# A change to a kernel

A Trainium2 kernel in raw Bass. Each change is traced through the code before it is run; then its result is given, and at the end why.

## The inputs

From the reference program:

~~~python
D_MODEL = 1024
BATCH = 1
SEQ = 512
DEPTH = 1
CHUNK = 64
Q_BLOCK = 128
N_HEADS = 8
QK_NOPE_DIM = 64
QK_ROPE_DIM = 32
V_HEAD_DIM = 64
Q_LORA_RANK = 512
KV_LORA_RANK = 256
MLA_WIDTH = N_HEADS * V_HEAD_DIM
ROPE_THETA = 10000.0
POOL_WINDOWS = (2, 4, 8, 16)
N_POOL_GROUPS = len(POOL_WINDOWS)
POOL_WIDTH = D_MODEL // 2
POOL_GROUP_DIM = POOL_WIDTH // N_POOL_GROUPS
MIX_WIDTH = MLA_WIDTH + POOL_WIDTH
IN_COLS = Q_LORA_RANK + KV_LORA_RANK + QK_ROPE_DIM + POOL_WIDTH
D_FF = 2816
LN_EPS = 1e-5
RMS_EPS = 1e-6
N_SUBLAYERS = 3
ALPHA = (2.0 * DEPTH) ** 0.25
BETA = (8.0 * DEPTH) ** -0.25
kernel_name = "hybrid_mla_multiscale_pool_macaron_deepnorm_adaln"
_drawn_inputs = setup_inputs
def setup_inputs(seed: int = 0) -> dict:
    key = jax.random.key(seed)
    ks = jax.random.split(key, 24)
    f32 = jnp.float32
    def nrm(k, shape, scale):
        return jax.random.normal(k, shape, f32) * scale
    x = jax.random.normal(ks[0], (BATCH, SEQ, D_MODEL), f32)
    c = jax.random.normal(ks[1], (BATCH, D_MODEL), f32)
    offsets = jax.random.randint(ks[2], (BATCH, 1), 0, 1024, dtype=jnp.int32)
    positions = offsets + jnp.arange(SEQ, dtype=jnp.int32)[None, :]
    return {
        'x': x,
        'c': c,
        'positions': positions,
        'ln_in_g': 1.0 + nrm(ks[3], (D_MODEL,), 0.02),
        'ln_in_b': nrm(ks[4], (D_MODEL,), 0.02),
        'w_ada': nrm(ks[5], (DEPTH, D_MODEL, N_SUBLAYERS * 3 * D_MODEL), 0.5 * D_MODEL ** -0.5),
        'b_ada': nrm(ks[6], (DEPTH, N_SUBLAYERS * 3 * D_MODEL), 0.02),
        'ffn1_w_in': nrm(ks[7], (DEPTH, D_MODEL, 2 * D_FF), D_MODEL ** -0.5),
        'ffn1_w_out': nrm(ks[8], (DEPTH, D_FF, D_MODEL), BETA * D_FF ** -0.5),
        'w_in': nrm(ks[9], (DEPTH, D_MODEL, IN_COLS), D_MODEL ** -0.5),
        'q_norm_g': 1.0 + nrm(ks[10], (DEPTH, Q_LORA_RANK), 0.02),
        'kv_norm_g': 1.0 + nrm(ks[11], (DEPTH, KV_LORA_RANK), 0.02),
        'w_uq': nrm(ks[12], (DEPTH, Q_LORA_RANK, N_HEADS * (QK_NOPE_DIM + QK_ROPE_DIM)), Q_LORA_RANK ** -0.5),
        'w_ukv': nrm(ks[13], (DEPTH, KV_LORA_RANK, N_HEADS * (QK_NOPE_DIM + V_HEAD_DIM)), KV_LORA_RANK ** -0.5),
        'pool_w': nrm(ks[14], (DEPTH, N_POOL_GROUPS, POOL_GROUP_DIM, POOL_GROUP_DIM), POOL_GROUP_DIM ** -0.5),
        'pool_b': nrm(ks[15], (DEPTH, N_POOL_GROUPS, POOL_GROUP_DIM), 0.02),
        'pool_scale': 1.0 + nrm(ks[16], (DEPTH, POOL_WIDTH), 0.02),
        'w_out': nrm(ks[17], (DEPTH, MIX_WIDTH, D_MODEL), BETA * MIX_WIDTH ** -0.5),
        'ffn2_w_in': nrm(ks[18], (DEPTH, D_MODEL, 2 * D_FF), D_MODEL ** -0.5),
        'ffn2_w_out': nrm(ks[19], (DEPTH, D_FF, D_MODEL), BETA * D_FF ** -0.5),
        'post_ln_g': 1.0 + nrm(ks[20], (DEPTH, N_SUBLAYERS, D_MODEL), 0.02),
        'post_ln_b': nrm(ks[21], (DEPTH, N_SUBLAYERS, D_MODEL), 0.02),
    }
def setup_inputs(seed=0):
    import zlib
    import numpy as np
    out = dict(_drawn_inputs(seed))
    spreads = {}
    factors = {'ln_in_g': 3.003,
     'ln_in_b': 2.864,
     'b_ada': 5.94,
     'q_norm_g': 8.0,
     'kv_norm_g': 8.0,
     'w_uq': 5.049,
     'pool_b': 8.0,
     'pool_scale': 8.0}
    for name, (base, spread) in spreads.items():
        noise = np.random.default_rng([zlib.crc32(name.encode()), seed]).standard_normal(out[name].shape)
        drawn = base * np.exp(spread * noise) if base else spread * noise
        out[name] = __import__('jax').numpy.asarray(drawn.astype(out[name].dtype))
    for name, factor in factors.items():
        out[name] = (out[name] * factor).astype(out[name].dtype)
    return out
~~~

## The kernel

This version passes the check below. Parts that the changes do not touch are left out, as marked.

~~~python
import math
from contextlib import ExitStack
import numpy as np
import concourse.bass as bass
from concourse import mybir
P = 128
TOK = 512
D = 1024
KD = D // P
D_FF = 2816
FT = D_FF // P
HEADS, NOPE, ROPE, VDIM = 8, 64, 32, 64
QR, KVR = 512, 256
KQ, KKV = QR // P, KVR // P
WINDOWS = (2, 4, 8, 16)
# ... lines 16 to 19 left out
ALPHA = 2.0 ** 0.25
LN_EPS, RMS_EPS = 1e-5, 1e-6
SUM_EPS = LN_EPS / ALPHA ** 2
# ... lines 23 to 26 left out
LEAD = 3
# ... lines 28 to 36 left out
DOWN = DPM * KD
# ... lines 38 to 43 left out
MX = F1_DOWN + DOWN
U_KNOPE = MX + N_PROJ
# ... lines 46 to 48 left out
F2 = MX + MIX
F2_DOWN = F2 + UP
UNITS = F2_DOWN + DOWN
S_UQ0 = U_UQ
FILL = ["q2", "q3", "q4", "q5", "p0", "p1", "q6", "q7", "p2", "p3"]
FILL_STEP = [3 * i // 2 for i in range(2 * len(FILL))]
# ... lines 55 to 61 stand in the diff
STEPS = HEADS * (TOK // P)
LAST_K = FT - 8 * (DPM - 1)
C_LNG = 0
C_LNB = C_LNG + 4 * KD
C_BADA = C_LNB + 4 * KD
# ... lines 67 to 71 left out
C_SIGN = C_FREQ + 1
C_RCNT = C_SIGN + 1
C_ID = C_RCNT + PADW
COLS = C_ID + P
# ... lines 76 to 78 left out
POOLED = [sum(d + 1 + 3 for d in range(g + 1)) for g in range(NPG)]
# ... lines 80 to 142 left out
def build(nc, xT, wunits, ada_w, c_rows, pos_rows, cols_dram, pool_w, outT):
    F32, F32R, BF16, I32 = (mybir.dt.float32, mybir.dt.float32r, mybir.dt.bfloat16, mybir.dt.int32)
    ALU, ACT, AX = mybir.AluOpType, mybir.ActivationFunctionType, mybir.AxisListType
    ADD, SUB, MUL = ALU.add, ALU.subtract, ALU.mult
    with ExitStack() as ctx:
        def sb(name, shape, dt=F32, where=ctx):
            return where.enter_context(nc.sbuf_tensor(name, shape, dt))
        def sem(name):
            return ctx.enter_context(nc.semaphore(name))
        cols = sb("cols", [P, COLS])
# ... lines 153 to 170 left out
        y0 = sb("y0", [P, TOK])
        tmp = sb("tmp", [P, TOK])
        rstd = sb("rstd", [P, TOK])
        shift = sb("shift", [P, TOK])
# ... lines 175 to 189 left out
        ident = cols[:, C_ID:C_ID + P]
# ... lines 191 to 239 left out
        pos_i = shift[:].bitcast(I32)
        ang, turns, k1, k2, r1, r2, r3 = (s_sum[:], q_sum[:], tmp[:], rstd[:], sq[:, 0, :],
                                          sq[:, 1, :], y0[:])
        bank = [ctx.enter_context(nc.psum_tensor(f"bank{b}", [P, TOK], F32)) for b in range(8)]
        Y0 = 4
        MEAN, SQR = (6, 6, 2, 6), (7, 7, 3, 7)
        S_BANK, T_BANK, PV_BANK, FILL_BANK = (0, 1), (2, 3), 4, (5, 6, 7)
        POOL_BANK = (7, 6, 4, 7)
        SHIFT_BANK = FILL_BANK[FILL.index("p0") % 3]
        OUT_BANK = [FILL_BANK[(len(FILL) + m) % 3] for m in range(3)] + [0, 1, 4]
# ... lines 250 to 255 stand in the diff
        def open_h(p, k):
            if p == 1:
                return h_hi[:, k, :], h_lo[:, k, :]
# ... lines 259 to 292 left out
        s_st = [None] + [sem(f"stats_done{p}") for p in range(1, 4)]
        s_rq = [None] + [sem(f"root_act{p}") for p in range(1, 4)]
        s_rv = [None] + [sem(f"root_dve{p}") for p in range(1, 4)]
        s_nx = [None] + [sem(f"normal_steps{p}") for p in range(1, 4)]
        s_hf = [sem(f"h_full{p}") for p in range(4)]
        s_hh = [sem(f"h_hi_done{p}") for p in range(4)]
# ... lines 299 to 323 left out
        s_win = sem("window_sums")
        s_ph, s_pl = sem("pool_hi"), sem("pool_lo")
        s_s, s_mask, s_max = sem("scores_done"), sem("scores_masked"), sem("row_max_done")
        s_exp = sem("exp_done")
# ... lines 328 to 333 stand in the diff
        T_KN = N_PROJ
        T_V = T_KN + HEADS // 2
        T_Q = T_V + QB
        T_END = T_Q + 2
# ... lines 338 to 340 left out
        def emptied(eng, t):
            if "a" in BY[t]:
                eng.wait_ge(s_eva, sum(EVA[:t + 1]))
            if "d" in BY[t]:
                eng.wait_ge(s_evd, sum(EVD[:t + 1]))
        def group_ready(eng, t):
            if t < T_V:
                at = (s_grp, t - T_KN + 1) if t < T_V - 1 else (s_used, U_KNOPE + 1)
            elif t < T_Q:
# ... lines 350 to 371 left out
        def _(sp):
            sp.dma_start(cols[:], cols_dram).then_inc(s_cols, 16)
# ... lines 374 to 377 left out
            sp.dma_start(c_act[:], c_rows).then_inc(s_c, 16)
            def unit(n):
                slot, width = n % RAWS, unit_width(n)
                if n >= RAWS:
                    sp.wait_ge(s_lo, n - RAWS + 1)
# ... lines 383 to 385 left out
                sp.dma_start(dst, source(n, wunits)).then_inc(s_raw[slot], 16)
            def ada(a):
                if a >= 2:
                    sp.wait_ge(s_adadone, ADA_FIRST + a - 1)
                sp.dma_start(ada_ring[:, a % 2, :], ada_w[ADA_FIRST + a]).then_inc(s_ada[a % 2], 16)
            for k in range(KD):
                if k < RAWS:
                    unit(k)
                for i, t in enumerate((KD + k, k)):
                    a = 2 * k + i
                    if a >= FIRST_RING:
                        sp.wait_ge(s_adadone, a - FIRST_RING + 1)
                    sp.dma_start(ada_first[:, a % FIRST_RING, :], ada_w[t])\
# ... lines 399 to 403 left out
            sp.dma_start(pos_i, pos_rows).then_inc(s_pos, 16)
# ... lines 405 to 411 left out
            for n in range(split_next(F1, EARLY + RING_TILES - 3) + RAWS + 1, MX + RAWS + LEAD):
                unit(n)
            sp.wait_ge(s_adadone, ADA)
            sp.wait_ge(s_used, MX)
            sp.dma_start(poolw[:], pool_w).then_inc(s_poolw, 16)
            for n in range(MX + RAWS + LEAD, MX + N_PROJ + RAWS + LEAD):
                unit(n)
            sp.wait_ge(s_krp, 3)
            sp.wait_ge(s_used, MX + N_PROJ)
            for r in (NOPE, NOPE + ROPE):
                sp.dma_start(K[r:r + ROPE, :, :],
# ... lines 423 to 433 stand in the diff
        def _(pe):
            mm = nc.tensor.matmul
            def mm3(out, lhs, rhs, first, last):
                (lh, ll), (rh, rl) = lhs, rhs
                mm(out, lh, rh, start=first, stop=False)
                mm(out, lh, rl, start=False, stop=False)
                return mm(out, ll, rh, start=False, stop=last)
# ... lines 441 to 444 left out
            def whole_unit(n, out, p=0):
                for k in range(KD):
                    if p and n in (MX + OPEN, F2 + OPEN):
# ... lines 448 to 450 left out
            def up(base, f, t):
                for j in range(2):
# ... lines 453 to 456 left out
                    elif j == 0 and t == 3:
                        pe.wait_ge(s_un[2], OPEN)
                    elif j == 0 and t == 4:
                        pe.wait_ge(s_prod[f], 1)
                    elif j == 1 and t == 2:
                        pe.wait_ge(s_wc, 2)
                    whole_unit(n, bank[up_bank(f, t) + j][:], 2 if f else 0)
            def transpose_x(k):
                if k >= 2:
                    pe.wait_ge(s_tfree, k - 1)
                for t in range(QB):
                    last = nc.tensor.transpose(bank[6 + k % 2][:, t * P:(t + 1) * P],
                                               x_tok[:, t, k * P:(k + 1) * P], ident)
                last.then_inc(s_tp, 1)
            def early_units():
# ... lines 472 to 483 left out
                for k in range(KD - 1):
# ... lines 485 to 496 left out
                    pe.wait_ge(s_hh[0], k + 1)
# ... lines 498 to 505 left out
            def shift_mean(p):
                pe.wait_ge(s_e[p], 1)
                mm(bank[MEAN[p]][:], ones_t[:], x[:, 0, :], start=True, stop=True).then_inc(s_cm[p], 1)
# ... lines 509 to 512 left out
            def stats_mean(p):
                pe.wait_ge(s_e[p], KD)
                mm(bank[MEAN[p]][:], ones_d[:], x[:, KD - 1, :], start=False, stop=True).then_inc(s_st[p], 1)
            def stats_square(p):
                pe.wait_ge(s_sq[p], KD)
                mm(bank[SQR[p]][:], ones_d[:], sq[:, (KD - 1) % 2, :], start=False, stop=True)\
                    .then_inc(s_st[p], 1)
# ... lines 520 to 537 left out
            def opening(p, base):
                if p == 2:
                    pe.wait_ge(s_e[2], SPLIT_TILES)
                for j in range(OPEN):
                    pe.wait_ge(s_lo, base + j + 1)
                    for k in range(KD):
                        if j == 0:
# ... lines 545 to 549 left out
                            elif k == 4:
                                stats_square(p)
                            elif k == KD - 1:
# ... lines 553 to 572 left out
                            stats_begin(p)
                        last = mm3(y, w(n, kk * P), rhs(k), k == 0,
                                   j == per - 1 and kk == k_last - 1)
                    last.then_inc(s_used, 1)
# ... lines 577 to 582 stand in the diff
                    for t in range(EARLY // 2, FT):
                        up(base, f, t)
                else:
                    opening(p, base)
                    for t in range(OPEN // 2, FT):
                        up(base, f, t)
                def ready(k):
                    if k % 8 == 0 and k < 16:
                        return s_al[f], k + 8
# ... lines 592 to 598 stand in the diff
                if g == 0:
                    pe.wait_ge(s_poolw, 16)
                    pe.wait_ge(s_full, KKV + KQ)
                if g == NPG - 1:
                    pe.wait_ge(s_ps, 1)
                pe.wait_ge(s_win, POOLED[g])
                mm(bank[POOL_BANK[g]][:], poolw[:, g * P:(g + 1) * P], u[:, g, PADW:], start=True, stop=True)\
                    .then_inc(s_pg, 1)
            opening(1, MX)
            for t in range(OPEN, N_PROJ):
                pe.wait_ge(s_lo, MX + t + 1)
# ... lines 610 to 613 left out
                whole_unit(MX + t, bank[mix_bank(t)][:], 1)
                if t == 5:
                    pe.wait_ge(s_un[1], OPEN)
                    pe.wait_ge(s_msum, 1)
                    mm(bank[6][:], ones_t[:], s_sum[:], start=True, stop=True).then_inc(s_mst, 1)
                if t == 8:
                    pe.wait_ge(s_msum, KQ)
                    mm(bank[7][:], ones_t[:], q_sum[:], start=True, stop=True).then_inc(s_mst, 1)
# ... lines 622 to 733 left out
            for step in range(STEPS + QB):
# ... lines 735 to 738 left out
                if step == SHIFT_STEP:
                    pe.wait_ge(s_pr, 1)
                    mm(bank[SHIFT_BANK][:], ones_t[:], x[:, 0, :], start=True, stop=True).then_inc(s_cm[2], 1)
                if 0 <= step - 3 < STEPS:
                    transpose_probs(step - 3)
                if step in FILL_STEP:
                    fill(*divmod(FILL_STEP.index(step), 2))
# ... lines 746 to 755 left out
        def act_hi(act, n):
# ... lines 757 to 760 left out
            nc.scalar.activation(parts(n, 0, width)[0], raw[:, slot, 0:width], ACT.Copy)\
                .then_inc(s_hi, 1)
        def dve_lo(dve, n):
# ... lines 764 to 766 left out
            nc.vector.tensor_tensor(lo, raw[:, slot, 0:width], hi.bitcast(F32), SUB).then_inc(s_lo, 1)
        @block.scalar
        def _(act):
            fn = nc.scalar.activation
            def root(p, mean_at, split=None):
                act.wait_ge(s_st[p], mean_at)
                fn(tmp[:], bank[MEAN[p]][:], ACT.Square).then_inc(s_rq[p], 1)
                fn(shift[:], bank[MEAN[p]][:], ACT.Copy).then_inc(s_mc, 1)
                if split is not None:
                    act_hi(act, split)
                act.wait_ge(s_rv[p], 1)
# ... lines 778 to 783 stand in the diff
            def h_split(p, base):
                for m in range(KD):
                    act.wait_ge(s_nx[p], m + 1)
                    if m >= 2:
                        act.wait_ge(s_hl[p], m - 1)
                    fn(act_t[:, m % 2, :], x[:, m, :], ACT.Identity, scale=G[:, p, m:m + 1],
                       bias=B[:, p, m:m + 1]).then_inc(s_hf[p], 1)
                    act.wait_ge(s_hf[p], m + 1)
                    fn(norm_h(p, m)[0], act_t[:, m % 2, :], ACT.Copy).then_inc(s_hh[p], 1)
                    if m == 1:
                        act.wait_ge(s_r, p)
                        fn(s_sum[0:4, :], bank[SUM_BANK[p]][0:4, :], ACT.Copy).then_inc(s_rc, 1)
                    if m == 2:
                        act_hi(act, base + 1 + LEAD)
                    if m == 5:
                        act_hi(act, base + 2 + LEAD)
            def plain_high(p, m):
# ... lines 801 to 804 left out
                fn(open_h(p, m)[0], x[:, m, :], ACT.Identity, scale=G[:, p, m:m + 1]).then_inc(s_uh[p], 1)
            def square(p, m):
                if m == 0:
                    return
                if m == 1:
                    act.wait_ge(s_e[2] if p == 2 else s_xs[p], 1)
                    fn(q_sum[:], x[:, 0, :], ACT.Square).then_inc(s_sq[p], 1)
# ... lines 812 to 814 left out
                fn(sq[:, m % 2, :], x[:, m, :], ACT.Square).then_inc(s_sq[p], 1)
            def rope_tables():
# ... lines 817 to 819 left out
                fn(rope_t[64:96, :], rope_t[64:96, :], ACT.Sin, scale=-1.0,
                   bias=halfpi[64:96, :]).then_inc(s_ropet, 1)
                fn(rope_t[96:128, :], r1[96:128, :], ACT.Sin,
                   scale=cols[96:128, C_SIGN:C_SIGN + 1]).then_inc(s_ropet, 1)
            def up(base, f, a_hi):
                for t in range(FT + 1):
                    if t < FT and split_next(base, 2 * t) is not None and (f == 0 or t >= 2):
                        act_hi(act, split_next(base, 2 * t))
                    if t >= 1:
                        act.wait_ge(s_prod[f], t)
                        fn(a_hi[:, t - 1, :], act_t[:, (t - 1) % 2, :], ACT.Copy).then_inc(s_ah[f], 1)
# ... lines 831 to 834 left out
                    elif t < FT:
# ... lines 836 to 844 left out
            def ffn(base, f, p, a_hi):
                up(base, f, a_hi)
                for m in range(KD):
                    for j in range(DPM):
                        n = base + UP + DPM * m + j + LEAD
                        if j == DPM - 1 and m < KD - 1:
                            square(p, m)
                            if f == 0 and m == 1:
                                plain_high(p, 0)
                            if f == 0 and m >= 1:
# ... lines 855 to 865 stand in the diff
            def normal(t, i):
                fn(x_tok[:, t, i * TOK:(i + 1) * TOK], bank[TOKEN_BANK[i][t]][:], ACT.Identity,
                   scale=trstd[:, t:t + 1], bias=tshift[:, t:t + 1]).then_inc(s_xna, 1)
            def affine(k):
                act.wait_ge(s_tp, k + 1)
                fn(x[:, k, :], bank[6 + k % 2][:], ACT.Identity, scale=cols[:, C_LNG + k:C_LNG + k + 1],
                   bias=cols[:, C_LNB + k:C_LNB + k + 1]).then_inc(s_tfree, 1)
# ... lines 873 to 877 left out
            for k in range(KD):
# ... lines 879 to 882 left out
                fn(act_t[:, k % 2, :], x[:, k, :], ACT.Identity, scale=first_col[:, k, 0:1],
                   bias=first_col[:, k, 1:2]).then_inc(s_hf[0], 1)
                act.wait_ge(s_hf[0], k + 1)
                fn(h_hi[:, k, :], act_t[:, k % 2, :], ACT.Copy).then_inc(s_hh[0], 1)
# ... lines 887 to 894 left out
            h_split(1, MX)
            def opened(t, dst, sq_dst):
                act.wait_ge(s_un[1], t + 1)
                fn(sq_dst, dst, ACT.Square, bias=wb(MX + t))
                fn(dst, dst, ACT.Identity, bias=wb(MX + t)).then_inc(s_eva, 1)
            def latent(t, dst, sq_dst):
                act.wait_ge(s_used, MX + t + 1)
                fn(dst, bank[mix_bank(t)][:], ACT.Copy)
                fn(sq_dst, bank[mix_bank(t)][:], ACT.Square).then_inc(s_eva, 1)
                act_hi(act, MX + t + LEAD)
            def rms_root(which):
                act.wait_ge(s_mv, 4 * which + 1)
                fn(y0[:], var[:], ACT.Ln).then_inc(s_ma, 1)
                act.wait_ge(s_ma, 2 * which + 1)
                fn(y0[:], y0[:], ACT.Exp, scale=-0.5).then_inc(s_ma, 1)
# ... lines 910 to 917 left out
            for j in range(KKV):
                act.wait_ge(s_full, j + 1)
                fn(ckvn_hi[:, j, :], ckv[:, j, 0:TOK], ACT.Copy).then_inc(s_lh, 1)
# ... lines 921 to 925 left out
            for j in range(KQ):
                act.wait_ge(s_full, KKV + j + 1)
                fn(cqn_hi[:, j, :], cq[:, j, :], ACT.Copy).then_inc(s_lh, 1)
            act_hi(act, MX + 9 + LEAD)
            act_hi(act, MX + 10 + LEAD)
            for j in range(HEADS // 2):
                t = T_KN + j
                group_ready(act, t)
                fn(K[0:NOPE, 2 * j, :], bank[mix_bank(t)][0:NOPE, :], ACT.Copy).then_inc(s_eva, 1)
# ... lines 935 to 941 left out
            def pool_high(g):
                act.wait_ge(s_ps, g + 1)
                fn(h_hi[:, HEADS // 2 + g, :], act_t[:, g % 2, :], ACT.Copy).then_inc(s_ph, 1)
            pool_high(0)
            pool_high(1)
            for hd in range(2):
                t = T_Q + hd
                group_ready(act, t)
                fn(Q[0:NOPE, hd, :], bank[mix_bank(t)][0:NOPE, :], ACT.Copy).then_inc(s_eva, 1)
            act_hi(act, S_UQ0 + LEAD)
            for step in range(STEPS + 5):
# ... lines 953 to 959 left out
                if 0 <= step - 3 < STEPS:
# ... lines 961 to 964 left out
                    fn(PT[hd % 2][:, 0:i + 1, i * P:(i + 1) * P],
                       bank[T_BANK[(step - 3) % 2]][:, 0:(i + 1) * P].rearrange("p (j n) -> p j n", n=P), ACT.Copy)\
                        .then_inc(s_te, 1)
                if step % 6 == 0 and step < 36:
                    act_hi(act, S_FILL + step // 6 + LEAD)
                if step in (4, 6):
                    pool_high(step // 2)
                if AFFINE_STEP <= step < AFFINE_STEP + KD:
                    m = step - AFFINE_STEP
                    fn(x[:, m, :], x[:, m, :], ACT.Identity, scale=cols[:, C_LNG + KD + m:C_LNG + KD + m + 1],
                       bias=cols[:, C_LNB + KD + m:C_LNB + KD + m + 1]).then_inc(s_res[1], 1)
                if step - 1 in FILL_STEP[1::2]:
                    gi = FILL_STEP[1::2].index(step - 1)
                    if FILL[gi][0] == "q":
                        hd = int(FILL[gi][1])
                        fill_ready(act, gi)
                        fn(Q[0:NOPE, hd % QRING, :], bank[FILL_BANK[gi % 3]][0:NOPE, :], ACT.Copy).then_inc(s_qn, 1)
                if step >= 8 and step % QB == 0:
# ... lines 983 to 985 left out
                    fn(h_hi[r0:r0 + VDIM, hd // 2, :], bank[PV_BANK][r0:r0 + VDIM, :], ACT.Copy).then_inc(s_mh, 1)
            act_hi(act, S_A + 1 + LEAD)
            for m in range(KD):
                if m >= SPLIT_TILES:
                    act_hi(act, S_OUT + m - SPLIT_TILES + LEAD)
                if m == KD - 1:
                    preload(4, ACT.Ln)
                plain_high(2, m)
                square(2, m)
            root(2, 1, F2 + LEAD)
# ... lines 996 to 1005 stand in the diff
        def _(dve):
            tt, ts, stt, cp = (nc.vector.tensor_tensor, nc.vector.tensor_scalar,
                               nc.vector.scalar_tensor_tensor, nc.vector.tensor_copy)
            junk_ring = var[:].bitcast(BF16)
            junks = [var[:].bitcast(BF16), tmp[:].bitcast(BF16)]
            def ada(slot_ap, loaded, t, prev_done, junk=junk_ring):
# ... lines 1012 to 1014 left out
                stt(junk, slot_ap, 1.0, c_act[:], MUL, MUL, accum_out=mod[:, t:t + 1])\
# ... lines 1016 to 1023 left out
            def c8(c):
                return cols[:, c:c + KD]
            def add_bias(a, b):
                col(tt(modb[:, a:b], mod[:, a:b], cols[:, C_BADA + a:C_BADA + b], ADD))
            def derive_in(s):
                sh, sc = 3 * KD * s, 3 * KD * s + KD
                add_bias(sh, sh + 2 * KD)
                col(ts(scale1[:, s, :], modb[:, sc:sc + KD], 1.0, None, ADD))
                col(tt(G[:, s, :], scale1[:, s, :], c8(C_LNG + s * KD), MUL))
                col(tt(B0[:, s, :], scale1[:, s, :], c8(C_LNB + s * KD), MUL))
                col(tt(B[:, s, :], B0[:, s, :], modb[:, sh:sh + KD], ADD))
            def derive_gb(p):
                for i, c in enumerate((G, B)):
                    col(cp(gb[:, p - 1, :, i], c[:, p, :]))
                col(tt(gb[:, p - 1, :, 2], G[:, p, :], gb[:, p - 1, :, 0].bitcast(F32), SUB))
                tt(gb[:, p - 1, :, 3], B[:, p, :], gb[:, p - 1, :, 1].bitcast(F32), SUB).then_inc(s_gb, 1)
            def derive_gate(s):
                g = 3 * KD * s + 2 * KD
                add_bias(g, g + KD)
                col(ts(gate[:, s, :], modb[:, g:g + KD], (1.0 if s == 1 else 0.5) / ALPHA, None, MUL))
            def root(p, both_at, split=None):
                dve.wait_ge(s_st[p], both_at)
                dve.wait_ge(s_rq[p], 1)
                stt(var[:], bank[SQR[p]][:], SUM_EPS, tmp[:], ADD, SUB).then_inc(s_rv[p], 1)
                if split is not None:
                    dve_lo(dve, split)
                dve.wait_ge(s_mc, p)
                for m in range(3):
                    centre(p, m, shift)
                dve.wait_ge(s_rq[p], 3)
                tt(tmp[:], y0[:], y0[:], MUL).then_inc(s_rv[p], 1)
                dve.wait_ge(s_rv[p], 2)
# ... lines 1056 to 1061 stand in the diff
                dve.wait_ge(s_rv[p], 4)
                for m in range(KD):
                    if m >= 3:
                        centre(p, m, bank[MEAN[p]])
                    dve.wait_ge(s_cen[p], m + 1)
                    tt(x[:, m, :], x[:, m, :], bank[SQR[p]][:], MUL).then_inc(s_nx[p], 1)
                    if base is not None and m == 3:
                        dve_lo(dve, base + 1 + LEAD)
                    if base is not None and m == KD - 1:
                        dve_lo(dve, base + 2 + LEAD)
            def plain_low(p, m):
                dve.wait_ge(s_uh[p], m + 1)
                hi, lo = open_h(p, m)
                stt(lo, x[:, m, :], G[:, p, m:m + 1], hi.bitcast(F32), MUL, SUB).then_inc(s_ul[p], 1)
# ... lines 1076 to 1079 left out
            def residual(p, m, ready_at):
# ... lines 1081 to 1083 left out
                if m == 1:
                    dve.wait_ge(s_cm[p], 1)
                    cp(shift[:], bank[MEAN[p]][:]).then_inc(s_cc[p], 1)
                if m >= 1:
                    dve.wait_ge(s_xs[p], m + 1)
                stt(x[:, m, :], y_bank(p, m)[:], gate[:, p - 1, m:m + 1], x[:, m, :], MUL, ADD)\
                    .then_inc(s_e[p], 1)
            def product(base, f, t):
                dve.wait_ge(s_silu[f], t + 1)
                if f == 1 and t < OPEN // 2:
                    dve.wait_ge(s_un[2], 2 * t + 2)
                    stt(act_t[:, t, :], open_gu[t][1], wb(base + 2 * t + 1), act_t[:, t, :], ADD, MUL)\
# ... lines 1096 to 1145 left out
            def ffn(base, f, p):
# ... lines 1147 to 1150 left out
                for t in range(early, FT + 1):
                    for j in range(2):
                        if t < FT and (f == 0 or 2 * t + j >= LEAD):
# ... lines 1154 to 1166 left out
                for m in range(KD):
                    for j in range(DPM):
                        n = base + UP + DPM * m + j + LEAD
# ... lines 1170 to 1180 left out
                        derive_in(2)
                        derive_gb(2)
                        derive_gate(2)
                residual(p, KD - 1, (s_used, base + UP + DPM * KD))
# ... lines 1185 to 1192 stand in the diff
                    nc.vector.bn_stats(bn6[:, t, i, :], bank[TOKEN_BANK[i][t]][:]).then_inc(s_bn, 1)
            for t in range(QB):
                dve.wait_ge(s_bn, (BN_PARTS - 1) * QB + t + 1)
                nc.vector.bn_aggr(meanvar[:, t, :], bn6[:, t, :, :]).then_inc(s_bn, 1)
# ... lines 1197 to 1202 left out
            rt(ts(tvar[:], meanvar[:, :, 1], LN_EPS, None, ADD))
            rt(ts(ttmp[:].bitcast(I32), tvar[:].bitcast(I32), 1, None, ALU.logical_shift_right))
            rt(ts(trstd[:].bitcast(I32), ttmp[:].bitcast(I32), -1.0, float(ROOT_MAGIC), MUL, ADD))
            for i in range(ROOT_NEWTON):
                rt(tt(ttmp[:], trstd[:], trstd[:], MUL))
                rt(stt(ttmp[:], ttmp[:], -0.5, tvar[:], MUL, MUL))
                rt(stt(trstd[:], ttmp[:], 1.5, trstd[:], ADD, MUL))
            rt(stt(tshift[:], meanvar[:, :, 0], -1.0, trstd[:], MUL, MUL))
            assert nroot[0] == ROOT_STEPS
            dve.wait_ge(s_cact, 1)
            def first_low(k):
                dve.wait_ge(s_hh[0], k + 1)
                tt(h_lo[:, k, :], act_t[:, k % 2, :], h_hi[:, k, :].bitcast(F32), SUB).then_inc(s_hl[0], 1)
            dve.wait_ge(s_bp, 2)
            for k in range(KD):
                for i in range(2):
# ... lines 1219 to 1222 left out
                    stt(junks[a % 2], ada_first[:, a % FIRST_RING, :], 1.0, c_act[:], MUL, MUL,
                        accum_out=mod_pair[:, k, i:i + 1]).then_inc(s_adadone, 1)
                dve.wait_ge(s_adadone, 2 * k + 2)
                tt(first_col[:, k, :], mod_pair[:, k, :], bias_pair[:, k, :], ADD).then_inc(s_fc, 1)
# ... lines 1227 to 1238 left out
            def rms_newton(which, src, scale):
                dve.wait_ge(s_mst, which + 1)
                b = 4 * which
                ts(var[:], src, scale, RMS_EPS, MUL, ADD).then_inc(s_mv, 1)
                dve.wait_ge(s_ma, 2 * which + 2)
                tt(tmp[:], y0[:], y0[:], MUL).then_inc(s_mv, 1)
                dve.wait_ge(s_mv, b + 2)
                stt(tmp[:], tmp[:], -0.5, var[:], MUL, MUL).then_inc(s_mv, 1)
                dve.wait_ge(s_mv, b + 3)
                stt(src, tmp[:], 1.5, y0[:], ADD, MUL).then_inc(s_mv, 1)
                dve.wait_ge(s_mv, b + 4)
            def u_out(g):
                dve.wait_ge(s_used, MX + 3 + KQ + g + 1)
                cp(u[:, g, PADW:], bank[mix_bank(3 + KQ + g)][:]).then_inc(s_evd, 1)
            def opened(t, dst, rows=slice(0, P)):
                dve.wait_ge(s_used, MX + t + 1)
# ... lines 1255 to 1257 left out
                tt(dst, dst, bank[SQR[1]][rows, :], MUL).then_inc(s_un[1], 1)
# ... lines 1259 to 1265 left out
            stt(tmp[r, :], tmp[r, :], wb(MX + 2)[r, :], rope_t[r, :], ADD, MUL).then_inc(s_krp, 1)
            dve.wait_ge(s_krp, 1)
            cp(y0[64:96, :], tmp[96:128, :]).then_inc(s_krp, 1)
            dve.wait_ge(s_krp, 2)
            tt(k_rope[64:96, :], y0[64:96, :], tmp[64:96, :], ADD).then_inc(s_krp, 1)
# ... lines 1271 to 1283 left out
            for j in range(KQ):
                stt(cq[:, j, :], cq[:, j, :], qg[:, j:j + 1], bank[7][:], MUL, MUL).then_inc(s_full, 1)
# ... lines 1286 to 1296 left out
            def pool_scaled(g):
# ... lines 1298 to 1300 left out
                ts(act_t[:, g % 2, :], bank[POOL_BANK[g]][:], cols[:, C_PB + g:C_PB + g + 1],
                   cols[:, C_PS + g:C_PS + g + 1], ADD, MUL).then_inc(s_ps, 1)
# ... lines 1303 to 1311 left out
            for step in range(STEPS + 5):
# ... lines 1313 to 1325 left out
                if step - 1 in FILL_STEP[1::2]:
# ... lines 1327 to 1332 left out
                    else:
                        if n == 0:
                            dve.wait_ge(*res_done(1))
                        stt(x[:, n, :], src[:], gate[:, 1, n:n + 1], x[:, n, :], MUL, ADD).then_inc(s_pr, 1)
                if step % 6 == 2:
                    lo_after(S_FILL + step // 6)
                if step == SHIFT_STEP + 1:
                    dve.wait_ge(s_cm[2], 1)
                    cp(shift[:], bank[SHIFT_BANK][:]).then_inc(s_cc[2], 1)
                if step >= 8 and step % QB == 0:
# ... lines 1343 to 1345 left out
                    tt(h_lo[r0:r0 + VDIM, hd // 2, :], bank[PV_BANK][r0:r0 + VDIM, :],
                       h_hi[r0:r0 + VDIM, hd // 2, :].bitcast(F32), SUB).then_inc(s_ml, 1)
            def mixer_residual(m):
# ... lines 1349 to 1352 left out
                stt(x[:, m, :], y_bank(2, m)[:], gate[:, 1, m:m + 1], x[:, m, :], MUL, ADD).then_inc(s_e[2], 1)
# ... lines 1354 to 1368 left out
            for t in range(OPEN // 2):
                for j in range(2):
                    n, dst = 2 * t + j, open_gu[t][j]
                    dve.wait_ge(s_used, F2 + n + 1)
                    stt(dst, shift[:], wg(F2 + n), bank[OPEN_BANK[2][n]][:], MUL, ADD).then_inc(s_evu, 1)
                    dve.wait_ge(s_evu, n + 1)
                    tt(dst, dst, bank[SQR[2]][:], MUL).then_inc(s_un[2], 1)
            ffn(F2, 1, 3)
        @block.gpsimd
        def _(pool):
            tt, ts = nc.gpsimd.tensor_tensor, nc.gpsimd.tensor_scalar
            def h_low(p, m):
                pool.wait_ge(s_hh[p], m + 1)
                hi, lo = norm_h(p, m)
                tt(lo, act_t[:, m % 2, :], hi.bitcast(F32), SUB).then_inc(s_hl[p], 1)
# ... lines 1384 to 1395 left out
            def sums(p):
                if p != 2:
                    pool.wait_ge(s_cc[p], 1)
                    pool.wait_ge(*res_done(p - 1))
                    for m in range(KD):
                        tt(x[:, m, :], x[:, m, :], shift[:], SUB).then_inc(s_xs[p], 1)
                for m in range(1, KD - 1):
                    pool.wait_ge(s_e[p], m + 1)
                    if m == 1:
                        if p != 2:
                            pool.wait_ge(s_xs[p], 1)
                        tt(s_sum[:], x[:, 0, :], x[:, 1, :], ADD).then_inc(s_acc[p], 1)
                    else:
                        pool.wait_ge(s_acc[p], 2 * m - 2)
                        tt(s_sum[:], s_sum[:], x[:, m, :], ADD).then_inc(s_acc[p], 1)
                    pool.wait_ge(s_sq[p], m + 1)
                    tt(q_sum[:], q_sum[:], sq[:, m % 2, :], ADD).then_inc(s_acc[p], 1)
# ... lines 1413 to 1420 left out
            ts(bias_pair[:, :, 0], cols[:, C_BADA + KD:C_BADA + 2 * KD], 1.0, 0.0, ADD, ADD).then_inc(s_bp, 1)
            ts(bias_pair[:, :, 1], cols[:, C_BADA:C_BADA + KD], 1.0, 0.0, MUL, ADD).then_inc(s_bp, 1)
# ... lines 1423 to 1427 left out
            tt(s_sum[:], s_sum[:], sq[:, 0, :], ADD).then_inc(s_msum, 1)
            pool.wait_ge(s_eva, 4)
            tt(q_sum[:], q_sum[:], sq[:, 1, :], ADD).then_inc(s_msum, 1)
# ... lines 1431 to 1434 left out
            for j in (2, 3):
                pool.wait_ge(s_eva, 3 + j)
                pool.wait_ge(s_msum, j)
                tt(q_sum[:], q_sum[:], sq[:, j % 2, :], ADD).then_inc(s_msum, 1)
# ... lines 1439 to 1443 left out
            def windows(g):
# ... lines 1445 to 1447 left out
                for d in range(g + 1):
                    s, dst = 1 << d, wsum[:, d % 2, :]
                    win(tt(dst[:, 2 * s - 1:end], src[:, 2 * s - 1:end], src[:, s - 1:end - s], ADD))
                    src = dst
                wn, mean = WINDOWS[g], wsum[:, (g + 1) % 2, :]
                win(ts(mean[:, PADW:], src[:, PADW:], 1.0 / wn, 0.0, MUL, ADD))
                win(tt(mean[:, PADW:PADW + wn], src[:, PADW:PADW + wn],
                       cols[:, C_RCNT:C_RCNT + wn], MUL))
                win(tt(u[:, g, PADW:], mean[:, PADW:], u[:, g, PADW:], SUB))
                assert nwin[0] == POOLED[g]
            windows(0)
            for j in range(KQ):
                pool.wait_ge(s_lh, KKV + j + 1)
                tt(cqn_lo[:, j, :], cq[:, j, :], cqn_hi[:, j, :].bitcast(F32), SUB).then_inc(s_ll, 1)
            for g in range(1, NPG):
                windows(g)
            def pool_low(g):
                pool.wait_ge(s_ph, g + 1)
                tt(h_lo[:, HEADS // 2 + g, :], act_t[:, g % 2, :],
                   h_hi[:, HEADS // 2 + g, :].bitcast(F32), SUB).then_inc(s_pl, 1)
            low_after = {0: 0, 1: 1, 4: 2, 6: 3}
            for step in range(STEPS):
                n = (step % QB + 1) * P
                pool.wait_ge(s_inv, step + 1)
                ts(prob[:, step % 4, 0:n], prob[:, step % 4, 0:n], inverse[:, step:step + 1], 0.0, MUL, ADD)\
# ... lines 1473 to 1475 left out
                if step in SHIFTED_AFTER:
                    m = SHIFTED_AFTER[step]
                    pool.wait_ge(s_cc[2], 1)
                    pool.wait_ge(s_pr, min(m + 1, SPLIT_TILES) if m < SPLIT_TILES else 1)
                    tt(x[:, m, :], x[:, m, :], shift[:], SUB).then_inc(s_xs[2], 1)
# ... lines 1481 to 1489 stand in the diff
    import concourse.bacc as bacc
    from concourse.bass_utils import run_bass_kernel_spmd
    a = {k: np.asarray(v) for k, v in inputs.items()}
    def tiles(w):
# ... lines 1494 to 1508 left out
    units[MX:MX + N_PROJ] = tiles(proj)
# ... lines 1510 to 1525 left out
    cols = np.concatenate([
# ... lines 1527 to 1546 left out
~~~

## The check

Each version is built for the chip and then run in the instruction-level simulator with its race detector on. The run must end, and the outputs must be finite and agree with the reference within bounds. A version can fail by a data race, a semaphore race, a deadlock, NaN or inf, wrong values, a read of memory that it has not written, or a refusal by the build. The simulator fills memory that was never written with NaN and refuses most reads of bytes that still belong to an earlier tile.

## Change 1, to the kernel above

~~~diff
--- before.py
+++ after.py
@@ -55,7 +55,12 @@
 SHIFT_STEP = FILL_STEP[2 * FILL.index("p0") + 1] + 3
 SHIFTED_AFTER = {18: 0, 19: 1, 20: 4, 21: 5, 22: 6, 23: 7, 27: 2, 30: 3}
 AFFINE_STEP = 4
-POOL_LAST = (1, 4, 6)
+LAST_POOL = (1, 2, 3)
+LAST_PE = (4, 5, 6, 7)
+LAST_SCALED = (0, 1, 2, 4, 5, 6, 7)
+LAST_ACT_OUT = (0, 1, 2, 5)
+LAST_POOL_OUT = (4, 6)
+LAST_STORED = (0, 1, 3, 2, 4, 5, 6, 7)
 S_FILL = S_UQ0 + 1
 S_A = S_FILL + len(FILL) // 2
 S_OUT = S_A + SPLIT_TILES // 2
@@ -250,6 +255,7 @@
         OUT_BANK += OUT_BANK[0:2]
         def y_bank(p, m):
             return bank[OUT_BANK[m] if p == 2 else Y0 + m % 2]
+        ROOT_BANK, CENTRED_BANK = (0, 1, 7), (2, 3, 4, 5)
         OPEN_BANK = {1: (0, 1, 2, 3), 2: (0, 1, 4, 5)}
         SUM_BANK = {1: 5, 2: 7}
         open_gu = [(sq[:, 0, :], sq[:, 1, :]), (y0[:], tmp[:])]
@@ -328,6 +334,7 @@
         s_t, s_te = sem("probs_transposed"), sem("pt_ready")
         s_pv, s_inv, s_nrm = sem("pv_done"), sem("row_sum_inverse"), sem("probs_normalised")
         s_pf, s_mc = sem("pool_finished"), sem("mean_copied")
+        s_pc = sem("centred_by_matmul")
         s_cen = [None] + [sem(f"centred{p}") for p in range(1, 4)]
         s_mh, s_ml = sem("attn_hi"), sem("attn_lo")
         block = ctx.enter_context(nc.Block())
@@ -423,11 +430,15 @@
                              k_rope[NOPE:NOPE + ROPE, None, :].to_broadcast([ROPE, HEADS, TOK])).then_inc(s_kall, 16)
             for n in range(MX + N_PROJ + RAWS + LEAD, UNITS):
                 unit(n)
-            for m in range(KD):
-                if m in POOL_LAST:
-                    sp.wait_ge(s_pf, POOL_LAST.index(m) + 1)
+            for m in LAST_STORED:
+                if m in LAST_ACT_OUT:
+                    sp.wait_ge(s_hh[3], LAST_ACT_OUT.index(m) + 1)
+                elif m == LAST_POOL[-1]:
+                    sp.wait_ge(s_pf, len(LAST_POOL) + 2)
+                elif m in LAST_POOL_OUT:
+                    sp.wait_ge(s_pf, len(LAST_POOL) + 3 + LAST_POOL_OUT.index(m))
                 else:
-                    sp.wait_ge(s_hh[3], m + 1 - sum(n < m for n in POOL_LAST))
+                    sp.wait_ge(s_nx[3], len(LAST_SCALED) + 1)
                 sp.dma_start(outT[m], x[:, m, :]).then_inc(s_out, 16)
             sp.wait_ge(s_out, 16 * KD)
         @block.tensor
@@ -577,6 +588,12 @@
             def down(base, per, p, rhs, k_last, ready):
                 for m in range(KD):
                     down_tile(base, per, p, rhs, k_last, m, ready)
+            def last_centred():
+                for b, m in tuple(zip(CENTRED_BANK, LAST_PE))[1:]:
+                    mm(bank[b][:], ident, x[:, m, :], start=True, stop=False)
+                pe.wait_ge(s_mc, 3)
+                for b in CENTRED_BANK:
+                    mm(bank[b][:], ident, shift[:], start=False, stop=True).then_inc(s_pc, 1)
             def ffn(base, f, p, a_hi, a_lo):
                 if f == 0:
                     early_units()
@@ -592,7 +609,9 @@
                     return (s_al[f], k + 1) if k >= 16 else None
                 down(base + UP, DPM, p + 1, lambda k: (a_hi[:, k, :], a_lo[:, k, :]), LAST_K, ready)
                 if f == 1:
+                    mm(bank[CENTRED_BANK[0]][:], ident, x[:, LAST_PE[0], :], start=True, stop=False)
                     stats_end(p + 1)
+                    last_centred()
             pe.wait_ge(s_ones, 2)
             ffn(F1, 0, 0, a_hi1, a_lo1)
             def pool_group(g):
@@ -778,6 +797,14 @@
                 fn(y0[:], var[:], ACT.Ln).then_inc(s_rq[p], 1)
                 act.wait_ge(s_rq[p], 2)
                 fn(y0[:], y0[:], ACT.Exp, scale=-0.5).then_inc(s_rq[p], 1)
+            def last_root():
+                act.wait_ge(s_st[3], 1)
+                fn(tmp[:], bank[MEAN[3]][:], ACT.Square).then_inc(s_rq[3], 1)
+                fn(shift[:], bank[MEAN[3]][:], ACT.Copy, scale=-1.0).then_inc(s_mc, 1)
+                act.wait_ge(s_rv[3], 1)
+                fn(y0[:], bank[SQR[3]][:], ACT.Abs_reciprocal_sqrt).then_inc(s_rq[3], 1)
+                act.wait_ge(s_rv[3], 4)
+                fn(rstd[:], bank[ROOT_BANK[2]][:], ACT.Copy).then_inc(s_rq[3], 1)
             def preload(n, func):
                 act.wait_ge(s_ones, 3)
                 fn(unused[:, n:n + 1], halfpi[:], func)
@@ -855,11 +882,14 @@
                                 plain_high(p, m)
                         if n < UNITS:
                             act_hi(act, n)
-                preload(2 + f, ACT.Ln)
+                preload(2 + f, ACT.Abs_reciprocal_sqrt if f else ACT.Ln)
                 if f == 0:
                     plain_high(p, KD - 1)
                 square(p, KD - 1)
-                root(p, 1, MX + LEAD if f == 0 else None)
+                if f == 0:
+                    root(p, 1, MX + LEAD)
+                else:
+                    last_root()
             act.wait_ge(s_c, 16)
             fn(c_act[:], c_act[:], ACT.Silu).then_inc(s_cact, 1)
             act_hi(act, 0)
@@ -996,10 +1026,8 @@
             preload(5, ACT.Silu)
             h_split(2, F2)
             ffn(F2, 1, 3, a_hi2)
-            for m in range(KD):
-                if m in POOL_LAST:
-                    continue
-                act.wait_ge(s_nx[3], m + 1)
+            for m in LAST_ACT_OUT:
+                act.wait_ge(s_nx[3], LAST_SCALED.index(m) + 1)
                 fn(x[:, m, :], x[:, m, :], ACT.Identity, scale=cols[:, C_LNG + 3 * KD + m:C_LNG + 3 * KD + m + 1],
                    bias=cols[:, C_LNB + 3 * KD + m:C_LNB + 3 * KD + m + 1]).then_inc(s_hh[3], 1)
         @block.vector
@@ -1056,6 +1084,38 @@
                 stt(tmp[:], tmp[:], -0.5, var[:], MUL, MUL).then_inc(s_rv[p], 1)
                 dve.wait_ge(s_rv[p], 3)
                 stt(bank[SQR[p]][:], tmp[:], 1.5, y0[:], ADD, MUL).then_inc(s_rv[p], 1)
+            def last_norm():
+                mean, square = bank[MEAN[3]], bank[SQR[3]]
+                z, w, r = (bank[b] for b in ROOT_BANK)
+                dve.wait_ge(s_st[3], 2)
+                dve.wait_ge(s_rq[3], 1)
+                stt(square[:], square[:], SUM_EPS, tmp[:], ADD, SUB).then_inc(s_rv[3], 1)
+                dve.wait_ge(s_mc, 3)
+                centre(3, 0, mean)
+                dve.wait_ge(s_rv[3], 1)
+                dve.wait_ge(s_rq[3], 2)
+                tt(z[:], square[:], y0[:], MUL).then_inc(s_rv[3], 1)
+                dve.wait_ge(s_rv[3], 2)
+                stt(w[:], z[:], -0.5, y0[:], MUL, MUL).then_inc(s_rv[3], 1)
+                dve.wait_ge(s_rv[3], 3)
+                stt(r[:], w[:], 1.5, y0[:], ADD, MUL).then_inc(s_rv[3], 1)
+                dve.wait_ge(s_rv[3], 4)
+                for m in LAST_SCALED:
+                    if m == 0:
+                        dve.wait_ge(s_cen[3], 1)
+                        scaled = tt(x[:, m, :], x[:, m, :], r[:], MUL)
+                    elif m in LAST_POOL:
+                        dve.wait_ge(s_pf, LAST_POOL.index(m) + 1)
+                        scaled = tt(x[:, m, :], x[:, m, :], r[:], MUL)
+                    else:
+                        dve.wait_ge(s_pc, LAST_PE.index(m) + 1)
+                        dve.wait_ge(s_rq[3], 3)
+                        scaled = tt(x[:, m, :], bank[CENTRED_BANK[LAST_PE.index(m)]][:], rstd[:], MUL)
+                    scaled.then_inc(s_nx[3], 1)
+                m, c = LAST_SCALED[-1], 3 * KD + LAST_SCALED[-1]
+                dve.wait_ge(s_nx[3], len(LAST_SCALED))
+                ts(x[:, m, :], x[:, m, :], cols[:, C_LNG + c:C_LNG + c + 1],
+                   cols[:, C_LNB + c:C_LNB + c + 1], MUL, ADD).then_inc(s_nx[3], 1)
             def centre(p, m, mean):
                 tt(x[:, m, :], x[:, m, :], mean[:], SUB).then_inc(s_cen[p], 1)
             def normalise(p, base=None):
@@ -1185,8 +1245,11 @@
                 if f == 0:
                     plain_low(p, KD - 2)
                     plain_low(p, KD - 1)
-                root(p, 2, MX + LEAD if f == 0 else None)
-                normalise(p, MX if f == 0 else None)
+                if f == 0:
+                    root(p, 2, MX + LEAD)
+                    normalise(p, MX)
+                else:
+                    last_norm()
             for i in range(BN_PARTS):
                 for t in range(QB):
                     dve.wait_ge(s_tok, QB * i + t + 1)
@@ -1481,9 +1544,19 @@
             sums(2)
             h_split(2)
             ffn(1, 3, a_hi2, a_lo2)
-            for m in POOL_LAST:
+            pool.wait_ge(s_mc, 3)
+            for m in LAST_POOL:
+                tt(x[:, m, :], x[:, m, :], shift[:], ADD).then_inc(s_pf, 1)
+            pool.wait_ge(s_pf, len(LAST_POOL))
+            pool.wait_ge(s_rq[3], 3)
+            m = LAST_POOL[-1]
+            tt(x[:, m, :], x[:, m, :], rstd[:], MUL).then_inc(s_pf, 1)
+            for m in (LAST_POOL[-1], *LAST_POOL_OUT):
                 c = 3 * KD + m
-                pool.wait_ge(s_nx[3], m + 1)
+                if m == LAST_POOL[-1]:
+                    pool.wait_ge(s_pf, len(LAST_POOL) + 1)
+                else:
+                    pool.wait_ge(s_nx[3], LAST_SCALED.index(m) + 1)
                 ts(x[:, m, :], x[:, m, :], cols[:, C_LNG + c:C_LNG + c + 1],
                    cols[:, C_LNB + c:C_LNB + c + 1], MUL, ADD).then_inc(s_pf, 1)
 def kernel(**inputs):
~~~

### Trace

1. Hunks in order.
- Constants: `POOL_LAST` goes; `LAST_POOL` (1,2,3), `LAST_PE` (4,5,6,7), `LAST_SCALED`, output owners and store order appear.
- `ROOT_BANK` (0,1,7), `CENTRED_BANK` (2,3,4,5).
- New semaphore `s_pc`.
- SP: stores of `x` wait on `s_hh[3]`, `s_pf`, `s_nx[3]`.
- PE: `last_centred` writes banks 2..5 from `ident`, `x`, `shift`; one matmul goes before `stats_end`.
- ACT: `last_root` writes `tmp`, negated `shift`, `y0`, `rstd`; the preload function changes; the affine loop covers tiles 0,1,2,5.
- DVE: `last_norm` replaces `root` and `normalise` for the last norm.
- Pool: centres 1,2,3, scales 3, applies the affine to 3,4,6.

2. Tile ownership. DVE scales 0,1,2,4,5,6,7 and Pool scales 3. The affine is ACT 0,1,2,5, Pool 3,4,6, DVE 7: eight tiles, each once. `LAST_STORED` names each tile once.

3. Semaphore counts.
- `s_pf`: 1,2,3 centring, 4 the `rstd` product, 5 affine of 3, 6 affine of 4, 7 affine of 6. SP waits `len(LAST_POOL) + 2` = 5 for tile 3, then 6 and 7 for tiles 4 and 6.
- `s_nx[3]`: tiles 0,1,2,4,5,6,7 give 1..7, the last affine 8. ACT waits 1,2,3,5 for 0,1,2,5; Pool waits 4 and 6 for 4 and 6; SP waits 8 for 7.
- `s_hh[3]`: 0→1, 1→2, 2→3, 5→4, which SP matches.
- `s_rv[3]`: square 1, z 2, w 3, r 4. `s_rq[3]`: 1, 2, 3.
- Each is raised by one engine, so no value can be met by another increment.

4. Can the tail hang? ACT's `s_rv[3],1` needs DVE's first `stt`, which needs `s_st[3]` 2 and `s_rq[3]` 1. DVE's `s_rq[3],2` follows. ACT's `s_rv[3],4` needs r, which needs nothing later from ACT. Pool's tile 1 needs only `s_mc` 3. DVE's `s_pf` 1 and 2 come from Pool before Pool waits for `s_rq[3],3`. PE needs `s_mc` 3, which ACT gives before waiting for DVE. The chain has no cycle. `s_mc` is one per root, so 3 means the last one.

5. PE seeds. Does `mm(bank[b][:], ident, x[:, m, :], start=True, stop=False)` overwrite live data in banks 4 and 5? Those held `y_bank(3, 6)` and `y_bank(3, 7)`. `stats_end` stands before `last_centred`; its mean part has `pe.wait_ge(s_e[p], KD)`, so all eight residuals have read their y banks and written x. Bank 3 was last used in the up phase. Its products precede the down matmuls through `ready`.
The early seed of bank 2 reads x[4] before that wait. It needs `s_e[3]` at 5. Tile 7 of the down product reuses bank 5 after residual 5, which needs such a wait, but `down_tile` is left out. The printed lines show no missing order, only an unseen one.

6. Accumulation. For bank 2 the first matmul has start=True, matmuls to other banks intervene, and then `start=False` adds `shift`. The Trainium skill's page on PSUM says first_mm clears only its own bank and quadrants, so the bits of bank 2 survive. Result: ident·x + ident·(−mean). `scale=-1.0` gives the sign, and Pool uses ADD with the same `shift`. DVE's tile 0 subtracts the positive bank 6. The signs agree.
`s_pc` k follows matmul k into bank 2,3,4,5, matching tiles 4..7. Matmuls complete in program order, so the seeds have read x before DVE overwrites it.

7. Lifetime of `shift`. The old value is read by Pool's `sums(3)`. Residuals wait `s_xs[p]`, the mean waits for all residuals, and ACT waits for the mean. The overwrite is ordered. PE and Pool read the new value after `s_mc` 3, and no later write is printed.

8. x[1..3] under Pool: the ACT squares of these tiles were awaited in `sums`, and `s_mc` also follows the mean. DVE then waits for each tile's `s_pf`. Tile 3 is multiplied after `s_pf` 3 and gets its affine after `s_pf` 4, so the Q7 cores have their waits.

9. Arithmetic. square = E[x²] + eps − mean². y = 1/sqrt(square). z = v·y, w = −0.5·z·y, r = (w+1.5)·y: one Newton step. A rough seed is repaired quadratically. `preload` evaluates the function on `halfpi`, whose Ln was already taken. The skill names trouble with Rsqrt and Reciprocal; on Abs_reciprocal_sqrt it does not say.

10. Operands. Every DVE instruction in `last_norm` has at most one PSUM tensor input: square with tmp or y0, z with y0, w with y0, the mean bank with x, r with x, a centred bank with `rstd` from SBUF. Outputs to PSUM are fp32. Pool touches only SBUF. `C_LNG + c` with c = 3·8+7 = 31 lies inside the 32 columns, and likewise for `C_LNB`.

11. Bank 7 is both SQR[3] and r. ACT reads square for y0, and r is written only after `s_rq[3]` 2. z and w go to banks 0 and 1, free since the up phase. ACT's two reads of bank 6 end before `s_mc` 3, and only then does `centre(3, 0, mean)` read it. No write to any of these banks is unordered.

12. Readers of bank 7 after r: ACT runs `fn(rstd[:], bank[ROOT_BANK[2]][:], ACT.Copy)` on `s_rv[3],4`. DVE, past its own wait for 4, runs `tt(x[:, m, :], x[:, m, :], r[:], MUL)` for tile 0, whose `s_cen` wait is long met. Nothing orders the two, and both read the same bank and quadrants. For bank 7, step 11 covered only writes, so it does not close this. The skill's page on PSUM counts ACT read against DVE read as a collision on silicon. As memory accesses they are two reads of unchanged bytes. Whether the check reports a read pair is not shown. It would report one only if it models banks rather than data order.

13. `rstd` in its new role: written by ACT after r, read by DVE and Pool after `s_rq[3],3`. Its printed earlier use is the rope scratch `k2`, long finished. Other uses are left out.

14. Weighing. The counts, signs, bank reuse and operands all close. The riskiest new access is the shared read of bank 7 after `s_rv[3]` 4. As data it is closed by both engines' waits for `s_rv[3]` 4 after r is written and by no later write, while as a bank conflict it stays open. Second is the seed of bank 2, resting on an unseen wait. A pass is the likelier forecast, with a bank conflict as the main alternative.

Verdict before the run: it passes the check (chance of passing: 66 in 100).

### Result

The version failed with a data race.

~~~text
PsumBankConflict: PSUM bank conflict (core 0): DVE READ(bank7) and the earlier Activation READ(bank7) both use PSUM bank 7, partitions 0-31, and nothing orders them: the earlier instruction is Activation instruction #497 and engine DVE is only synchronized with Activation instructions through #496.
Prior Instruction I-6338 : ACT Activation wait:S[root_dve3]>=4 out=[dt.float32@rstd_set:[[512, 128], [1, 512]]] in=[dt.float32@bank7_set:[[512, 128], [1, 512]], 0, 1, 0] func=ActivationFunctionType.Copy  update:S[root_act3]++1
Current Instruction I-7743 : DVE TensorTensor wait:S[centred3]>=1 out=[dt.float32@x_set:[[4096, 128], [1, 512]]] in=[dt.float32@x_set:[[4096, 128], [1, 512]], dt.float32@bank7_set:[[512, 128], [1, 512]]] op=AluOpType.mult  update:S[normal_steps3]++1
~~~

## Trying a fix

Step 12 found this pair: I-6338 is ACT's copy of bank 7 into `rstd`, I-7743 is DVE's tile 0 product. DVE is synchronized only through #496, not #497. The fix makes `s_rq[3]` 3 precede every read of `r`, which also covers tiles 1 and 2.

~~~diff
--- before.py
+++ after.py
@@ -1101,4 +1101,5 @@
                 stt(r[:], w[:], 1.5, y0[:], ADD, MUL).then_inc(s_rv[3], 1)
                 dve.wait_ge(s_rv[3], 4)
+                dve.wait_ge(s_rq[3], 3)
                 for m in LAST_SCALED:
                     if m == 0:
@@ -1110,5 +1111,4 @@
                     else:
                         dve.wait_ge(s_pc, LAST_PE.index(m) + 1)
-                        dve.wait_ge(s_rq[3], 3)
                         scaled = tt(x[:, m, :], bank[CENTRED_BANK[LAST_PE.index(m)]][:], rstd[:], MUL)
                     scaled.then_inc(s_nx[3], 1)
~~~

ACT's copy now finishes before DVE reads `r` for tiles 0, 1 and 2, and the moved wait still covers the `rstd` products. ACT needs only `s_rv[3]` 4, which DVE raises before waiting, so no cycle arises and no count changes. What remains is a fault the first one hid: the seed of bank 2, an old user of `rstd`, or accuracy of the new root. The printed orders make a pass likely. Chance of passing: 86 in 100.

The patched version passed the check.

The run confirms the cure in the check; the patched version was not run on a chip. The wait takes away only the overlap of ACT's copy with DVE's products of tiles 0 to 2, and those products all read bank 7, so that overlap is the fault itself. It could equally stand in the tile 0 branch. "every read of `r`" is too wide: ACT's copy reads `r` itself and raises `s_rq[3]` to 3, so only DVE's reads follow it.

## Why change 1 failed

The deciding rule, from the Trainium skill's PSUM page and the message: two engines on one bank and quadrant must be ordered, read against read included. Before the change, the printed `root` and `normalise` left the finished root in `bank[SQR[p]]` to DVE, and ACT's `root` read only the mean bank.

A chip would be harmed if the reads overlap: the page reports `PSUM_COLLISION`, status 1004 and wrong data for ScalarE read with VectorE read. Whether this kernel's reads overlap on a chip was not tested.

The trace in hindsight. Step 12 found the exact pair, then discounted it: "Whether the check reports a read pair is not shown." The check's text names a data race and does not mention banks, but the page the step cited counts reads against reads, and the result shows that the check does too. The step treated unchanged bytes as a defence, although the rule concerns use of the bank, not data order. The printed `dve.wait_ge(s_rq[3], 3)` in the tile 4 branch, absent from the branches for 0, 1 and 2, settled before the run that the order was missing. Step 12 also left out that tiles 1 and 2 read the bank unordered too.

Step 14 therefore weighed a certain missing order as only the alternative to a pass. Its phrase "As data it is closed" answered a question the rule does not ask.

Step 8 has a slip that does not bear on the result: DVE waits for `s_pf` only for tiles 1 and 2, because `LAST_SCALED` leaves tile 3 to Pool.

Its second suspicion, the early seed of bank 2, is not confirmed. The message does not name it, and the patched version passed with that seed unchanged. The wait that orders its read of x[4] is not printed.

To carry over. When two of TensorE, ScalarE and VectorE use the same quadrant of one PSUM bank, look for a wait that orders the two accesses, even where both are reads. Unchanged or disjoint bytes do not excuse the overlap.
